# MLA attention: softmax blocks transposed by DMA as scaled fp16 high/low halves, with new PSUM banks, pools and a deeper score pipeline

A Trainium2 kernel in Tile, reviewed for correctness before it was run.

## The reference

~~~python
import math
import jax, jax.numpy as jnp
from jax import lax
import numpy as np
D_MODEL = 1024
BATCH = 1
SEQ = 1024
DEPTH = 2
CHUNK = 64
Q_BLOCK = 128
N_MIXERS = 2
N_A = (DEPTH + 1) // 2
N_B = DEPTH // 2
MLA_HEADS = 8
MLA_NOPE = 128
MLA_ROPE = 64
MLA_V = 128
MLA_Q_RANK = 384
MLA_KV_RANK = 256
MLA_IN = MLA_Q_RANK + MLA_KV_RANK + MLA_ROPE
ROPE_THETA = 10000.0
DIFF_HEADS = 8
DIFF_HEAD_DIM = 64
DIFF_V = 2 * DIFF_HEAD_DIM
DIFF_IN = 3 * DIFF_HEADS * 2 * DIFF_HEAD_DIM
D_FF = -(-8 * D_MODEL // (3 * 256)) * 256
ALPHA = (2 * DEPTH) ** 0.25
BETA = (8 * DEPTH) ** -0.25
LN_EPS = 1e-5
RMS_EPS = 1e-6
NEG_BIG = -1e30
kernel_name = "hybrid_mla_diffattn_deepnorm_encoder"
def _layernorm(x, g, b):
    x32 = x.astype(jnp.float32)
    mu = jnp.mean(x32, axis=-1, keepdims=True)
    var = jnp.mean(jnp.square(x32 - mu), axis=-1, keepdims=True)
    y = (x32 - mu) * lax.rsqrt(var + LN_EPS) * g.astype(jnp.float32) + b.astype(jnp.float32)
    return y.astype(x.dtype)
def _rmsnorm(x, g):
    x32 = x.astype(jnp.float32)
    y = x32 * lax.rsqrt(jnp.mean(jnp.square(x32), axis=-1, keepdims=True) + RMS_EPS)
    return (y * g.astype(jnp.float32)).astype(x.dtype)
def _chunk_mask(q_start, seq):
    q_idx = q_start + jnp.arange(Q_BLOCK)
    k_idx = jnp.arange(seq)
    return (k_idx[None, :] // CHUNK) <= (q_idx[:, None] // CHUNK)
def _rope_tables(seq, dtype):
    inv_freq = ROPE_THETA ** (-jnp.arange(0, MLA_ROPE, 2, dtype=jnp.float32) / MLA_ROPE)
    ang = jnp.arange(seq, dtype=jnp.float32)[:, None] * inv_freq[None, :]
    return jnp.cos(ang).astype(dtype), jnp.sin(ang).astype(dtype)
def _apply_rope(x, cos, sin):
    x1, x2 = jnp.split(x, 2, axis=-1)
    return jnp.concatenate([x1 * cos - x2 * sin, x1 * sin + x2 * cos], axis=-1)
def _to_blocks(t, n_blocks):
    b = t.shape[0]
    t = t.reshape((b, n_blocks, Q_BLOCK) + t.shape[2:])
    return jnp.moveaxis(t, 1, 0)
def _from_blocks(t):
    t = jnp.moveaxis(t, 0, 1)
    return t.reshape((t.shape[0], t.shape[1] * t.shape[2]) + t.shape[3:])
def _mla_mixer(x, w_in, g_q, g_kv, w_uq, w_ukv, w_o):
    b, s, _ = x.shape
    h = x @ w_in
    c_q, c_kv, k_rope = jnp.split(h, [MLA_Q_RANK, MLA_Q_RANK + MLA_KV_RANK], axis=-1)
    c_q = _rmsnorm(c_q, g_q)
    c_kv = _rmsnorm(c_kv, g_kv)
    q = (c_q @ w_uq).reshape(b, s, MLA_HEADS, MLA_NOPE + MLA_ROPE)
    q_nope, q_rope = q[..., :MLA_NOPE], q[..., MLA_NOPE:]
    kv = (c_kv @ w_ukv).reshape(b, s, MLA_HEADS, MLA_NOPE + MLA_V)
    k_nope, v = kv[..., :MLA_NOPE], kv[..., MLA_NOPE:]
    cos, sin = _rope_tables(s, x.dtype)
    q_rope = _apply_rope(q_rope, cos[:, None, :], sin[:, None, :])
    k_rope = _apply_rope(k_rope, cos, sin)
    scale = (MLA_NOPE + MLA_ROPE) ** -0.5
    n_blocks = s // Q_BLOCK
    def block(args):
        i, qn_b, qr_b = args
        logits = (jnp.einsum('bqhd,bkhd->bhqk', qn_b, k_nope, preferred_element_type=jnp.float32)
                  + jnp.einsum('bqhd,bkd->bhqk', qr_b, k_rope, preferred_element_type=jnp.float32))
        logits = jnp.where(_chunk_mask(i * Q_BLOCK, s), logits * scale, NEG_BIG)
        p = jax.nn.softmax(logits, axis=-1)
        o = jnp.einsum('bhqk,bkhd->bqhd', p.astype(v.dtype), v, preferred_element_type=jnp.float32)
        return o.astype(x.dtype)
    o = lax.map(block, (jnp.arange(n_blocks), _to_blocks(q_nope, n_blocks), _to_blocks(q_rope, n_blocks)))
    o = _from_blocks(o).reshape(b, s, MLA_HEADS * MLA_V)
    return o @ w_o
def _diff_mixer(x, w_in, lam_q1, lam_k1, lam_q2, lam_k2, g_sub, w_o, lambda_init):
    b, s, _ = x.shape
    qk_w = DIFF_HEADS * 2 * DIFF_HEAD_DIM
    h = x @ w_in
    q, k, v = jnp.split(h, [qk_w, 2 * qk_w], axis=-1)
    q = q.reshape(b, s, DIFF_HEADS, 2, DIFF_HEAD_DIM)
    k = k.reshape(b, s, DIFF_HEADS, 2, DIFF_HEAD_DIM)
    v = v.reshape(b, s, DIFF_HEADS, DIFF_V)
    f32 = jnp.float32
    lam = (jnp.exp(jnp.sum(lam_q1.astype(f32) * lam_k1.astype(f32)))
           - jnp.exp(jnp.sum(lam_q2.astype(f32) * lam_k2.astype(f32))) + lambda_init)
    slopes = jnp.exp2(-8.0 * jnp.arange(1, DIFF_HEADS + 1, dtype=f32) / DIFF_HEADS)
    scale = DIFF_HEAD_DIM ** -0.5
    n_blocks = s // Q_BLOCK
    k_pos = jnp.arange(s)
    def block(args):
        i, q_b = args
        q_pos = i * Q_BLOCK + jnp.arange(Q_BLOCK)
        dist = jnp.abs(q_pos[:, None] - k_pos[None, :]).astype(f32)
        logits = jnp.einsum('bqhmd,bkhmd->bmhqk', q_b, k, preferred_element_type=f32) * scale
        logits = logits - slopes[:, None, None] * dist
        logits = jnp.where(_chunk_mask(i * Q_BLOCK, s), logits, NEG_BIG)
        p = jax.nn.softmax(logits, axis=-1)
        a = p[:, 0] - lam * p[:, 1]
        o = jnp.einsum('bhqk,bkhe->bqhe', a.astype(v.dtype), v, preferred_element_type=f32)
        return o.astype(x.dtype)
    o = lax.map(block, (jnp.arange(n_blocks), _to_blocks(q, n_blocks)))
    o = _from_blocks(o)
    o = _rmsnorm(o, g_sub) * (1.0 - lambda_init)
    return o.reshape(b, s, DIFF_HEADS * DIFF_V) @ w_o
def _swiglu(x, w_gu, w_down):
    gate, up = jnp.split(x @ w_gu, 2, axis=-1)
    return (jax.nn.silu(gate) * up) @ w_down
def setup_inputs(seed: int = 0) -> dict:
    key = jax.random.key(seed)
    ks = jax.random.split(key, 24)
    n = jax.random.normal
    f = jnp.float32
    d = D_MODEL
    return {
        "x": n(ks[0], (BATCH, SEQ, d), f),
        "mla_w_in": n(ks[1], (N_A, d, MLA_IN), f) * d ** -0.5,
        "mla_g_q": 1.0 + 0.02 * n(ks[2], (N_A, MLA_Q_RANK), f),
        "mla_g_kv": 1.0 + 0.02 * n(ks[3], (N_A, MLA_KV_RANK), f),
        "mla_w_uq": n(ks[4], (N_A, MLA_Q_RANK, MLA_HEADS * (MLA_NOPE + MLA_ROPE)), f) * MLA_Q_RANK ** -0.5,
        "mla_w_ukv": n(ks[5], (N_A, MLA_KV_RANK, MLA_HEADS * (MLA_NOPE + MLA_V)), f) * MLA_KV_RANK ** -0.5,
        "mla_w_o": n(ks[6], (N_A, MLA_HEADS * MLA_V, d), f) * (MLA_HEADS * MLA_V) ** -0.5 * BETA,
        "diff_w_in": n(ks[7], (N_B, d, DIFF_IN), f) * d ** -0.5,
        "diff_lam_q1": 0.1 * n(ks[8], (N_B, DIFF_HEAD_DIM), f),
        "diff_lam_k1": 0.1 * n(ks[9], (N_B, DIFF_HEAD_DIM), f),
        "diff_lam_q2": 0.1 * n(ks[10], (N_B, DIFF_HEAD_DIM), f),
        "diff_lam_k2": 0.1 * n(ks[11], (N_B, DIFF_HEAD_DIM), f),
        "diff_g_sub": 1.0 + 0.02 * n(ks[12], (N_B, DIFF_V), f),
        "diff_w_o": n(ks[13], (N_B, DIFF_HEADS * DIFF_V, d), f) * (DIFF_HEADS * DIFF_V) ** -0.5 * BETA,
        "ln_mix_g": 1.0 + 0.02 * n(ks[14], (DEPTH, d), f),
        "ln_mix_b": 0.02 * n(ks[15], (DEPTH, d), f),
        "ffn_w_gu": n(ks[16], (DEPTH, d, 2 * D_FF), f) * d ** -0.5,
        "ffn_w_down": n(ks[17], (DEPTH, D_FF, d), f) * D_FF ** -0.5 * BETA,
        "ln_ffn_g": 1.0 + 0.02 * n(ks[18], (DEPTH, d), f),
        "ln_ffn_b": 0.02 * n(ks[19], (DEPTH, d), f),
    }
def reference(x, mla_w_in, mla_g_q, mla_g_kv, mla_w_uq, mla_w_ukv, mla_w_o,
              diff_w_in, diff_lam_q1, diff_lam_k1, diff_lam_q2, diff_lam_k2, diff_g_sub, diff_w_o,
              ln_mix_g, ln_mix_b, ffn_w_gu, ffn_w_down, ln_ffn_g, ln_ffn_b):
    h = x
    for i in range(DEPTH):
        j = i // N_MIXERS
        if i % N_MIXERS == 0:
            mix = _mla_mixer(h, mla_w_in[j], mla_g_q[j], mla_g_kv[j], mla_w_uq[j], mla_w_ukv[j], mla_w_o[j])
        else:
            lambda_init = 0.8 - 0.6 * math.exp(-0.3 * i)
            mix = _diff_mixer(h, diff_w_in[j], diff_lam_q1[j], diff_lam_k1[j], diff_lam_q2[j], diff_lam_k2[j],
                              diff_g_sub[j], diff_w_o[j], lambda_init)
        h = _layernorm(ALPHA * h + mix, ln_mix_g[i], ln_mix_b[i])
        h = _layernorm(ALPHA * h + _swiglu(h, ffn_w_gu[i], ffn_w_down[i]), ln_ffn_g[i], ln_ffn_b[i])
    return h
_drawn_inputs = setup_inputs
def setup_inputs(seed=0):
    import zlib
    import numpy as np
    out = dict(_drawn_inputs(seed))
    spreads = {}
    factors = {'mla_g_q': 8.0, 'mla_g_kv': 8.0, 'diff_lam_k1': 8.0, 'diff_lam_q2': 8.0, 'diff_g_sub': 8.0}
    for name, (base, spread) in spreads.items():
        noise = np.random.default_rng([zlib.crc32(name.encode()), seed]).standard_normal(out[name].shape)
        drawn = base * np.exp(spread * noise) if base else spread * noise
        out[name] = __import__('jax').numpy.asarray(drawn.astype(out[name].dtype))
    for name, factor in factors.items():
        out[name] = (out[name] * factor).astype(out[name].dtype)
    return out
~~~

## The kernel before

This version passed the check below.

Parts that the change does not touch are left out, as marked.

~~~python
import itertools
import math
from contextlib import ExitStack
import concourse.bass as bass
import concourse.tile as tile
from concourse import mybir
from concourse._compat import with_exitstack
F32 = mybir.dt.float32
F32R = mybir.dt.float32r
AF = mybir.ActivationFunctionType
ALU = mybir.AluOpType
PSUM = bass.MemoryType.PSUM
DRAM = bass.MemoryType.DRAM
P = 128
S = 1024
D = 1024
NTB = S // P
KD = D // P
H = 8
RQ = 384
RKV = 256
NQ = RQ // P
NKV = RKV // P
ROPE = 64
DFF = 2816
NFF = DFF // P
ALPHA = 4.0 ** 0.25
LN_EPS = 1e-5
RMS_EPS = 1e-6
MLA_SCALE = float(192.0 ** -0.5)
LAMBDA_INIT = 0.8 - 0.6 * math.exp(-0.3)
BIGF = 3.0e38
PS_BUFS = (4, 2, 2)
PS_BUFS_A = (2, 3, 3)
PS_BUFS_B = (3, 2, 2, 1)
LAG = 5
LINE = (
    (0, 0), (0, 1), (0, 2), (1, 0), (1, 1), (1, 2), (0, 3), (2, 0), (2, 1), (2, 2), (1, 3), (0, 4), (0, 5), (2, 3), (1, 4),
    (1, 5), (2, 4), (3, 0), (3, 1), (3, 2), (2, 5), (3, 3), (3, 4), (3, 5),
)
LAST_ORDER = (6, 7, 4, 5, 2, 3, 0, 1)
# ... lines 42 to 74 left out
):
    nc = tc.nc
    V, A, G, T = nc.vector, nc.scalar, nc.gpsimd, nc.tensor
    cp = ctx.enter_context(tc.tile_pool(name="cp", bufs=1, side="right"))
    cst = cp.tile([P, 48], F32, tag="cst", name="cst")
    ones = cp.tile([P, P], F32R, tag="ones", name="ones")
    ident = cp.tile([P, P], F32, tag="ident", name="ident")
    cp.tile([P, 200], F32, tag="edge", name="edge")
    sp = ctx.enter_context(tc.tile_pool(name="sp", bufs=8))
    base = ctx.enter_context(tc.tile_pool(name="base", bufs=1))
    base.tile([P, 48], F32, tag="pad", name="pad")
    wp = ctx.enter_context(tc.tile_pool(name="wp", bufs=3))
    big = ctx.enter_context(tc.tile_pool(name="big", bufs=6))
    ps, ps_bufs, ps_stack = None, None, None
    def banks(name, bufs):
# ... lines 90 to 93 left out
        ps = ps_stack.enter_context(tc.tile_pool(name=name, bufs=1, space=PSUM, reuse_waits="tile"))
    banks("ps0", PS_BUFS_A)
    dr = ctx.enter_context(tc.tile_pool(name="dr", bufs=1, space=DRAM))
    mhalf = cst[:, 0:2]
    V.memset(mhalf, -0.5)
    mean = wp.tile([P, P], F32, tag="wr", name="mean", bufs=2)
    V.memset(mean, 1.0 / P)
    idle = ps.tile([P, 512], F32, tag="s", bufs=PS_BUFS_A[0], name="idle")
# ... lines 102 to 107 left out
    def big_tile(name, dt=F32R):
        return big.tile([P, 2, 1024], dt, tag="big", name=name)
    def ps_s(name):
        return ps.tile([P, 512], F32, tag="s", bufs=ps_bufs[0], name=name)
    def ps_m(name):
        return ps.tile([P, 512], F32, tag="m", bufs=ps_bufs[1], name=name)
    def ps_t(name):
        return ps.tile([P, 512], F32, tag="t", bufs=ps_bufs[2], name=name)
    def ps_o(name):
        return ps.tile([P, 512], F32, tag="o", bufs=ps_bufs[3], name=name) if len(ps_bufs) > 3 else ps_m(name)
    def small(name, n=1, tag="small", bufs=22):
        return sp.tile([P, 2], F32, tag=tag, name=name, bufs=bufs)[:, :n]
    def load_w(src, cols, name, hi=None, lo=None, eng=None, raw=None, ins=False):
        if raw is None:
            raw = wp.tile([P, 1024], F32, tag="wr", bufs=2, name=f"r_{name}")
        ends["load"] = nc.sync.dma_start(raw[:, :cols], src).ins
        if hi is None:
            hi = wp.tile([P, 1024], F32R, tag="wh", name=f"h_{name}")
            lo = wp.tile([P, 1024], F32R, tag="wl", name=f"l_{name}")
        ends["hi"] = A.copy(hi[:, :cols], raw[:, :cols]).ins
        j = (eng or G).tensor_tensor(lo[:, :cols], raw[:, :cols], f32(hi[:, :cols]), ALU.subtract)
        ends["low"] = j.ins
        return (hi, j.ins) if ins else (hi, lo)
    def mm3(ps_out, pairs):
        n = len(pairs)
# ... lines 133 to 138 left out
    def bcast_row(pool, src, n, name, tag, queue=None):
        t = pool.tile([P, n], F32, tag=tag, name=name, bufs=1)
        ends.setdefault("rows", []).append((queue or nc.gpsimd).dma_start(t, src.partition_broadcast(P)).ins)
        return t
    def behind(i, j):
        tc.add_manual_dep(
            i, j.name,
            mybir.DependencyInfo(mybir.DependencyClass.NoSync, mybir.DependencyReason.DATA),
            reason="kept in program order",
        )
    def layer_norm(z, sums, junk, y, g, b, name, dst, n=1):
        nmu, ssq, ve, rs = (
            small(f"{t}_{name}", 2, t if n > 1 else "small", 4 if n > 1 else 22) for t in ("nmu", "ssq", "ve", "rs")
        )
        V.tensor_scalar(nmu[:, 0:1], sums[:, 0:1], sums[:, 1:2], -1.0 / (32 * D), ALU.add, ALU.mult)
        order = [V.tensor_scalar(nmu[:, 1:2], sums[:, 0:1], sums[:, 1:2], -1.0 / D, ALU.add, ALU.mult).ins]
        squares = [
            A.activation(
                junk[i], z[:, i * 512:(i + 1) * 512], AF.Square,
                bias=nmu[:, 0:1], scale=1.0 / 32, accum_out=ssq[:, i:i + 1],
            )
            for i in range(2)
        ]
        centred = V.scalar_tensor_tensor(y, z, nmu[:, 1:2], g, ALU.add, ALU.mult)
        ve, rs = ve[:, :1], rs[:, :1]
        order += [centred.ins, V.tensor_scalar(ve, ssq[:, 0:1], ssq[:, 1:2], LN_EPS, ALU.add, ALU.add).ins]
        scaled = G.tensor_tensor(rs, ve, mhalf[:, 0:1], ALU.pow)
        for i in range(n):
            c = slice(i * D // n, (i + 1) * D // n)
            order.append(V.scalar_tensor_tensor(y[:, c], y[:, c], rs, b[:, c], ALU.mult, ALU.add).ins)
            nc.sync.dma_start(dst[:, c], y[:, c])
        ends["ln"] = order
        return squares[0].ins, centred.ins, scaled.ins
    def to_xT(y, xT, tb, name, where):
        hf, c = tb // 4, (tb % 4) * P
        for kq in range(0, KD, 4):
            pt = where[kq // 4](f"xTp_{name}_{kq}")
            for k in range(4):
                tr(pt[:, k * P:(k + 1) * P], y[:, (kq + k) * P:(kq + k + 1) * P])
            pv = pt.rearrange("p (k t) -> p k t", k=4)
            hi = xT[0][hf][:, kq:kq + 4, c:c + P]
            lo = xT[1][hf][:, kq:kq + 4, c:c + P]
            A.copy(hi, pv)
            V.tensor_tensor(lo, pv, f32(hi), ALU.subtract)
    def new_xT(pool, name):
        t = {
            (p, hf): pool.tile([P, KD, 512], F32R, tag=f"xT{p}{hf}", name=f"xT{p}{hf}_{name}")
# ... lines 186 to 189 left out
    def softmax_block(lp, q_pass, s_bias, i, scale, name, sm=None):
# ... lines 191 to 193 left out
        l = lp.tile([P, 1024], F32, tag="l", name=f"l_{name}")
        mx = BIGF
        for b in range(nb):
            s = ps_s(f"s_{name}_{b}")
            ks = slice(b * w, (b + 1) * w)
            for j, (lh, rh) in enumerate(q_pass):
                T.matmul(s[:, :w], lh, rh[:, ks], start=(j == 0), stop=(j == len(q_pass) - 1))
            bv = s_bias[:, 896 - P * i + b * w:896 - P * i + (b + 1) * w]
            m = small(f"mx_{name}_{b}")
            V.tensor_tensor_reduce(l[:, ks], s[:, :w], bv, -scale, mx, ALU.add, ALU.min, m)
            mx = m
        whole = sm is None
        if whole:
            sm = small(f"sm_{name}")
        ends["exp"] = A.activation(l[:, :n], l[:, :n], AF.Exp, bias=mx, scale=-1.0, accum_out=sm).ins
        if not whole:
            return l
        r = small(f"r_{name}")
        V.reciprocal(r, sm)
        return l, r
    def transpose_block(ptp, pts, l, i, name):
        qc = (i % 2) * P
        for jq in range(i // 4 + 1):
            nj = min(4, i + 1 - 4 * jq)
            pt = ps_t(f"pt_{name}_{jq}")
            for jj in range(nj):
                j = 4 * jq + jj
                tr(pt[:, jj * P:(jj + 1) * P], l[:, j * P:(j + 1) * P])
            for jp in range(2 * jq, 2 * jq + (nj + 1) // 2):
                n = min(2, i + 1 - 2 * jp)
                if i % 2 == 0:
                    pts[jp] = tuple(
                        ptp.tile([P, 2, 256], F32R, tag=f"pt{c}", name=f"pt{c}_{name}_{jp}") for c in "hl"
                    )
                src = pt[:, (jp % 2) * 256:(jp % 2) * 256 + n * P].rearrange("p (j q) -> p j q", j=n)
                hv, lv = (t[:, :n, qc:qc + P] for t in pts[jp])
                ends["pth"] = A.copy(hv, src).ins
                ends["ptl"] = V.tensor_tensor(lv, src, f32(hv), ALU.subtract).ins
    def pv_group(pts, g, v_of, name):
        po = ps_o(f"o_{name}")
        nj = 2 * g + 2
        for j in range(nj):
            hi, lo = pts[j // 2]
            vh, vl = v_of(j)
            c = slice(P, 256) if j == nj - 1 else slice(0, 256)
            first, last = j == 0, j == nj - 1
            for a, b, st, sp_ in ((vh, hi, first, False), (vh, lo, False, False), (vl, hi, False, last)):
                T.matmul(po[:, c], a, b[:, j % 2, c], start=st, stop=sp_, skip_group_check=True)
        return po
    def attention(score, turn, mix, fill, la, hp):
        blocks = [(h, i) for h in range(H - 1) for i in range(NTB)] + [(H - 1, i) for i in LAST_ORDER]
        for fn in fill.get(-1, ()):
            fn()
        for b in range(la):
            score(*blocks[b])
        for b, (h, i) in enumerate(blocks):
            if b and i % 2 == 0:
                mix(blocks[b - 1][0], blocks[b - 1][1] // 2)
            if b + la < len(blocks):
                with tc.high_priority(hp[0]):
                    score(*blocks[b + la])
            with tc.high_priority(hp[1]):
                turn(h, i)
            for fn in fill.get(b, ()):
                fn()
        mix(blocks[-1][0], blocks[-1][1] // 2)
    def out_proj(side, w_o, o_dram, x_src, x_dst, lng, lnb, xo):
        with tc.tile_pool(name="op0", bufs=2, side=side, reuse_waits="tile") as pool:
# ... lines 262 to 264 left out
            for h in range(H):
                dst = ()
                if h in (0, 1, 2, 3, 7):
                    t = big_tile(f"wo0_{h}")
                    dst = (t[:, 0], t[:, 1])
                elif h == 6:
                    t = pool.tile([P, 2, D], F32R, tag=f"wo{h}", name=f"wo0_{h}", bufs=1)
                    dst = (t[:, 0], t[:, 1])
                if h < H - 2:
                    wo.append(load_w(w_o[h], 1024, f"wo0_{h}", *dst))
                    continue
                raw = wp.tile([P, 1024], F32, tag="wr", bufs=2, name=f"r_wo0_{h}")
                nc.sync.dma_start(raw, w_o[h])
                wo.append(dst)
                if h == H - 2:
                    behind(A.copy(dst[0], raw).ins, ends["exp"])
                    behind(G.tensor_tensor(dst[1], raw, f32(dst[0]), ALU.subtract).ins, ends["norm"])
            prev = None
            for tb in LAST_ORDER:
                nm = f"a0_{tb}"
                of = pool.tile([P, H, P], F32, tag="of", name=f"of_{nm}", bufs=2)
                src = o_dram[tb // 2][:, :, (tb % 2) * P:(tb % 2) * P + P]
                nc.sync.dma_start(of, src.rearrange("h p q -> p h q"))
                ot = pool.tile([P, 2, D], F32R, tag="oh", name=f"oh_{nm}").rearrange("p a (h q) -> p a h q", h=H)
                oh, ol = ot[:, 0], ot[:, 1]
                first = tb == LAST_ORDER[0]
                for hs in (slice(0, 4), slice(4, 8)) if first else (slice(0, 8),):
                    i = A.copy(oh[:, hs], of[:, hs]).ins
                    j = V.tensor_tensor(ol[:, hs], of[:, hs], f32(oh[:, hs]), ALU.subtract).ins
                    if first:
                        behind(i, ends["pth"])
                        behind(j, ends["ptl"])
                if first:
                    behind(A.copy(wo[-1][0], raw).ins, i)
                    behind(V.tensor_tensor(wo[-1][1], raw, f32(wo[-1][0]), ALU.subtract).ins, j)
                zy = pool.tile([P, 2, D], F32, tag="zy", name=f"zy_{nm}")
                z, y = zy[:, 0], zy[:, 1]
                nc.sync.dma_start(z, x_src[tb * P:(tb + 1) * P, :])
                sums = small(f"sum_{nm}", 2)
                junk = []
                for nh in range(2):
# ... lines 306 to 309 left out
                    V.scalar_tensor_tensor(
                        z[:, c], z[:, c], ALPHA, m, ALU.mult, ALU.add, accum_out=sums[:, nh:nh + 1]
                    )
                if tb == LAST_ORDER[-1]:
# ... lines 314 to 319 left out
    class OutProj:
        HEADS = H - 2
        def __init__(self, side, w_dr, o_dram, o_here, x_src, x_dst, scale):
            self.st = ExitStack()
            self.pool = self.st.enter_context(tc.tile_pool(name="op1", bufs=2, side=side, reuse_waits="tile"))
            self.o_dram, self.o_here, self.x_src, self.x_dst, self.scale = o_dram, o_here, x_src, x_dst, scale
            self.oh, self.z, self.sums, self.m = {}, {}, {}, {}
            for tb in LAST_ORDER[:2]:
                self.of(tb)
            self.wo = []
            for h in range(H):
                if h < self.HEADS:
                    t = self.pool.tile([P, 2, D], F32, tag=f"wo{h}", name=f"wo1_{h}", bufs=1)
                    nc.sync.dma_start(t, w_dr[h])
                    t = t.bitcast(F32R)
                    self.wo.append((t[:, 0], t[:, 1]))
                else:
                    t = [wp.tile([P, D], F32, tag=f"w{p}", name=f"w{p}o1_{h}") for p in "hl"]
                    for p in range(2):
                        nc.sync.dma_start(t[p], w_dr[h][:, p])
                    self.wo.append([x.bitcast(F32R) for x in t])
        def turned(self, tb, after=None):
# ... lines 342 to 344 left out
            of = (wp if k < 4 else self.pool).tile(
# ... lines 346 to 349 left out
            if tb == LAST_ORDER[0]:
                hl = [wp.tile([P, D], F32R, tag=f"w{p}", name=f"o{p}_{nm}") for p in "hl"]
            else:
                if first:
                    t = self.pool.tile([P, 2, D], F32R, tag="oh", name=f"oh_{nm}", bufs=1)
# ... lines 355 to 359 left out
        def of(self, tb):
# ... lines 361 to 365 left out
            if first:
                self.z[tb] = self.pool.tile([P, D], F32, tag=f"z{tb}", name=f"z_{nm}", bufs=1)
# ... lines 368 to 379 left out
        def product(self, tb, nh, heads, stop):
# ... lines 381 to 386 left out
            for h in heads:
                for a, w in ((oh, 0), (oh, 1), (ol, 0)):
# ... lines 389 to 391 left out
                    )
        def added(self, tb, nh, scale, last):
            z, c = self.z[tb], slice(nh * 512, nh * 512 + 512)
            kw = {"accum_out": self.sums[tb][:, nh:nh + 1]} if last else {}
# ... lines 396 to 450 left out
    def new_x(pools, name):
        xo = {}
        for kh in range(2):
            xo[kh, 0] = [
                pools[0].tile([P, 4, 512], F32R, tag=f"x{p}{kh}", name=f"x{p}{kh}_{name}", bufs=1) for p in "hl"
            ]
        for tag, pool, keys in (("ra", pools[1], ((1, 0), (1, 1))), ("rb", pools[2], ((0, 0), (0, 1)))):
            for kh, th in keys:
                xo["r", kh, th] = pool.tile([P, 4, 512], F32, tag=tag, name=f"xr{kh}{th}_{name}", bufs=2)
        return xo
    def split(dst, src, eng):
        hi, lo = dst
        A.copy(hi, src)
        return eng.tensor_tensor(lo, src, f32(hi), ALU.subtract).ins
    turns = {"op": 0}
    def op_unit(src, eng, name, tags=("wh", "wl"), pool=None):
# ... lines 467 to 469 left out
        t = where.tile([P, 2, 512], F32R, tag=tag, name=f"op_{name}", bufs=6 if pool is where else 3)
        turns["hi"] = A.copy(t[:, 0], src).ins
        turns["last"] = eng.tensor_tensor(t[:, 1], src, f32(t[:, 0]), ALU.subtract).ins
        return t
    def swap(side):
        return "left" if side == "right" else "right"
    def ffn(side, xo, xst, pending, layer, x_src, x_dst, lng, lnb, next_x, spare=()):
        nm = f"f{layer}"
        groups = ((0, 4), (4, 8), (8, 10), (10, 11))
        h_dr = [dr.tile([7, P, b - a, 512], F32, name=f"h_dr{layer}_{a}") for a, b in groups]
        xst[2].close()
        st = ExitStack()
        pool = st.enter_context(tc.tile_pool(name=f"ff{layer}", bufs=1, side=side, reuse_waits="tile"))
        pool4 = st.enter_context(tc.tile_pool(name=f"ft{layer}", bufs=1, side=swap(side), reuse_waits="tile"))
# ... lines 484 to 487 left out
        pg_dr = dr.tile([npre // 2, P, 4, 512], F32, name=f"pg_dr{layer}")
# ... lines 489 to 507 left out
        def load_pre(n, eng):
            if n % 2 == 0:
                pg[n // 2] = big_tile(f"pg{layer}_{n}", F32).rearrange("p a (b c) -> p (a b) c", b=2)
            t = wp.tile([P, 2, 512], F32, tag="wr", name=f"gp{layer}_{n}", bufs=2)
# ... lines 512 to 521 left out
        def prepare(n, pr):
# ... lines 523 to 536 left out
            if pr == "7":
                s3 = wp.tile([P, 2, 512], F32, tag="wr", name=f"s3_{layer}_{n}", bufs=2)[:, 0]
# ... lines 539 to 592 left out
        def new_tmp(n):
# ... lines 594 to 596 left out
            tmp[n] = pool_a.tile([P, 4, 512], F32, tag="ra", name=f"tmp{layer}_{n}", bufs=2)
# ... lines 598 to 635 left out
        for key, where in (("t2", pool), ("t1", pool), ("b22", pool), ("t3", pool), ("t4", pool4)):
            xs[key] = [
                where.tile([P, 4, 512], F32R, tag=f"{key}{p}", name=f"{key}{p}_{nm}") for p in "hl"
# ... lines 639 to 679 left out
        pool = st.enter_context(tc.tile_pool(name=f"fd{layer}", bufs=1, side=side, reuse_waits="tile"))
        stx = ExitStack()
        poolh = stx.enter_context(tc.tile_pool(name=f"fh{layer}", bufs=2, side=swap(side), reuse_waits="tile"))
        poolx = stx.enter_context(tc.tile_pool(name=f"fx{layer}", bufs=1, side=swap(side), reuse_waits="tile"))
# ... lines 684 to 687 left out
        tt = {
            j: poolx.tile([P, 2, 512], F32, tag=f"tt{j}", name=f"tt{layer}_{j}")
            for j in (range(11) if swap(side) == "left" else reversed(range(11)))
        }
        chain, in_order, banks_read, w_low = [], [], [], []
        def load_down(dst, src):
            i = nc.sync.dma_start(dst, src).ins
            if in_order or len(chain) == 5:
                behind(i, chain[-1])
            chain.append(i)
        def from_h(s, name, tags=tags, late=False):
            for gi, (j0, j1) in enumerate(thirds):
                r = poolh.tile([P, 4, 512], F32, tag="rawh", name=f"rh{layer}_{name}_{gi}")
# ... lines 701 to 739 left out
        def t4():
# ... lines 741 to 751 left out
            for j in range(11):
                r = ready[j][0]
                t = poolx.tile([P, 2, 512], F32R, tag=f"tt{j}", name=f"wt4{layer}_{j}")
# ... lines 755 to 773 left out
        def rows(half, tb):
            return tb + 4 - 4 * half
        def added(half, cs, o, tb, acc=None, scale=1.0):
            n = rows(half, tb)
            banks_read.append(V.scalar_tensor_tensor(
# ... lines 779 to 806 left out
        for tb in range(4):
            z[tb] = pool.tile([P, D], F32, tag="zd", name=f"z{layer}_{tb}", bufs=4)
        for tb in range(4, 8):
            z[tb] = pool.tile([P, D], F32, tag="zu", name=f"z{layer}_{tb}", bufs=4)
# ... lines 811 to 866 left out
        else:
# ... lines 868 to 877 left out
            junk = wp.tile([P, 2, 512], F32, tag="wr", name=f"junk_{nm}", bufs=2)
# ... lines 879 to 893 left out
    o_dr = [[dr.tile([H, P, 256], F32, name=f"o_dr{l}_{g}") for g in range(4)] for l in range(2)]
    wo_dr = [dr.tile([P, 2, D], F32, name=f"wo_dr{h}") for h in range(H)]
    xs_dr = [dr.tile([S, D], F32, name=f"xs_dr{l}") for l in range(3)]
    lat4 = [[big_tile(f"c{p}{hf}").rearrange("p a (b t) -> p (a b) t", b=2) for hf in range(2)] for p in range(2)]
    ast = ExitStack()
    krp = ast.enter_context(tc.tile_pool(name="krp", bufs=1))
    lat2 = [big_tile("ck_hi"), krp.tile([P, 2, S], F32R, tag="cklo", name="ck_lo")]
# ... lines 901 to 905 left out
    early = ast.enter_context(tc.tile_pool(name="a1e", bufs=1))
    ba, cos, sin = (early.tile([P, S], F32, tag=n, name=n) for n in ("ba", "cos", "sin"))
    with tc.tile_pool(name="a0", bufs=2, side="right") as pool:
        xs, win = {}, []
        def load_x(tb, k0=0, k1=KD, queue=None):
            if tb not in xs:
                xs[tb] = [
                    pool.tile([P, D], dt, tag=tag, name=f"{tag}_{tb}", bufs=2 if tag == "x" else 3)
# ... lines 914 to 920 left out
        def load_w_in(k, n=1):
            hi = pool.tile([P, 704], F32R, tag=f"wih{k}", name=f"wih{k}", bufs=1)
            lo = pool.tile([P, 704], F32R, tag=f"wil{k}", name=f"wil{k}", bufs=1)
            raw = pool.tile([P, 704], F32, tag="wraw", name=f"wraw{k}", bufs=5)
            win.append((hi, lo))
            if n == 1:
                load_w(w_in_a[k], 704, f"win{k}", hi, lo, V, raw)
                return
            for c in (slice(0, 384), slice(384, 704)):
                nc.sync.dma_start(raw[:, c], w_in_a[k][:, c])
                behind(A.copy(hi[:, c], raw[:, c]).ins, ends["xh"])
                V.tensor_tensor(lo[:, c], raw[:, c], f32(hi[:, c]), ALU.subtract)
        load_x(0, 0, 2, nc.scalar)
        load_w_in(0, 2)
# ... lines 935 to 941 left out
        ends["win"] = ends["load"]
        behind(nc.sync.dma_start(ident, c_ident).ins, ends["win"])
        behind(A.copy(ones, mean).ins, ends["hi"])
        kt = pool.tile([P, NTB, P], F32, tag="kt", name="kt", bufs=1)
        late = [nc.sync.dma_start(kt, c_krope).ins]
        gq, gk = (bcast_row(pool, src, n, t, t, nc.sync) for src, n, t in ((g_q, RQ, "gq"), (g_kv, RKV, "gk")))
        for i in late + ends["rows"][-2:]:
            behind(i, ends["win"])
        def project(tbs):
            ms = [(ps_m(f"hq{tb}"), ps_t(f"hk{tb}")) for tb in tbs]
            for k in range(KD):
                kc = slice(k * P, (k + 1) * P)
                wh, wl = win[k]
                for tb, (hq, hk) in zip(tbs, ms):
                    _, xh, xl = xs[tb]
                    for lh, w, st, sp_ in (
                        (xh, wh, k == 0, False), (xh, wl, False, False), (xl, wh, False, k == KD - 1)
                    ):
                        T.matmul(hq[:, :384], lh[:, kc], w[:, 0:384], start=st, stop=sp_)
                        T.matmul(hk[:, :320], lh[:, kc], w[:, 384:704], start=st, stop=sp_)
            return ms
        def latents(tb, hq, hk):
            junk = pool.tile([P, 384], F32, tag="junk", name=f"junk{tb}")
            ssq = small(f"ssq{tb}", 2)
            A.activation(junk, hq[:, :384], AF.Square, accum_out=ssq[:, 0:1])
            A.activation(junk[:, :256], hk[:, :256], AF.Square, accum_out=ssq[:, 1:2])
            ve = small(f"cve{tb}", 2)
            V.tensor_scalar(ve[:, 0:1], ssq[:, 0:1], 1.0 / RQ, RMS_EPS, ALU.mult, ALU.add)
            V.tensor_scalar(ve[:, 1:2], ssq[:, 1:2], 1.0 / RKV, RMS_EPS, ALU.mult, ALU.add)
            rs = small(f"crs{tb}", 2)
            G.tensor_tensor(rs, ve, mhalf, ALU.pow)
            cn = pool.tile([P, 768], F32, tag="cn", name=f"cn{tb}")
            ra = pool.tile([P, 64], F32, tag="ra", name=f"ra{tb}")
            rb = pool.tile([P, 64], F32, tag="rb", name=f"rb{tb}")
            V.tensor_tensor(ra, hk[:, 256:320], kt[:, tb, 0:64], ALU.mult)
            V.tensor_tensor(rb[:, 0:32], hk[:, 288:320], kt[:, tb, 64:96], ALU.mult)
            V.tensor_tensor(rb[:, 32:64], hk[:, 256:288], kt[:, tb, 96:128], ALU.mult)
            V.tensor_tensor(cn[:, 640:704], ra, rb, ALU.add)
            V.tensor_tensor(cn[:, 704:768], ra, rb, ALU.add)
            V.scalar_tensor_tensor(cn[:, :384], hq[:, :384], rs[:, 0:1], gq, ALU.mult, ALU.mult)
            V.scalar_tensor_tensor(cn[:, 384:640], hk[:, :256], rs[:, 1:2], gk, ALU.mult, ALU.mult)
            return cn
        def turn_c(tb, cn):
            hf, c, tcs = tb // 4, slice((tb % 4) * P, (tb % 4) * P + P), slice(tb * P, tb * P + P)
            for k0, nk, dst in ((0, 4, [t[hf][:, :, c] for t in lat4]), (4, 2, [t[:, :, tcs] for t in lat2])):
                pc = ps_s(f"cp{tb}_{k0}")
                for k in range(nk):
                    tr(pc[:, k * P:(k + 1) * P], cn[:, (k0 + k) * P:(k0 + k + 1) * P])
                src = pc[:, :nk * P].rearrange("p (k t) -> p k t", k=nk)
                A.copy(dst[0], src)
                V.tensor_tensor(dst[1], src, f32(dst[0]), ALU.subtract)
        done = []
        for tbs in ((0, 1), (2,), (3,), (4,), (5,), (6,), (7,)):
# ... lines 995 to 1004 left out
    def constants():
        nc.gpsimd.dma_start(gs, g_sub)
        V.tensor_scalar(gs, gs, 1.0 - LAMBDA_INIT, None, ALU.mult)
        t = wp.tile([P, 5, 64], F32, tag="wr", name="lv", bufs=2)
        for i, src in enumerate((lam_q1, lam_k1, lam_q2, lam_k2)):
            nc.gpsimd.dma_start(t[:, i], src.partition_broadcast(P))
        dots = t[:, 4, :2]
        for i in range(2):
            V.tensor_tensor(t[:, 2 * i], t[:, 2 * i], t[:, 2 * i + 1], ALU.mult)
            V.tensor_reduce(dots[:, i:i + 1], t[:, 2 * i], mybir.AxisListType.X, ALU.add)
        A.activation(dots, dots, AF.Exp)
        V.tensor_tensor(nlam, dots[:, 1:2], dots[:, 0:1], ALU.subtract)
        V.tensor_scalar(nlam, nlam, -LAMBDA_INIT, None, ALU.add)
    with ast as st:
        pool = st.enter_context(tc.tile_pool(name="a1", bufs=2, reuse_waits="tile"))
        vp = st.enter_context(tc.tile_pool(name="a1v", bufs=12, side="right", reuse_waits="tile"))
        lp = st.enter_context(tc.tile_pool(name="a1l", bufs=4, side="right", reuse_waits="tile"))
        ptp = st.enter_context(tc.tile_pool(name="a1p", bufs=5, side="right", reuse_waits="tile"))
        for t, src in ((cos, c_cos), (sin, c_sin), (ba, c_bias_a)):
            behind(nc.sync.dma_start(t, src).ins, ends["win"])
        vt, qr, qn, kn, wts, lt, pts = {}, {}, {}, {}, {}, {}, {}
        def q_rope(pr, hf):
            if hf == 0:
                wts["p", pr] = load_w(w_a2[pr], 896, f"wa2_{pr}")
# ... lines 1029 to 1036 left out
            ra = early.tile([P, 512], F32, tag="qra", name=f"qra{pr}_{hf}")
            rb = early.tile([P, 512], F32, tag="qrb", name=f"qrb{pr}_{hf}")
            V.tensor_tensor(ra, m, cos[:, hs], ALU.mult)
            for a, b in ((0, 32), (32, 0), (64, 96), (96, 64)):
                V.tensor_tensor(rb[a:a + 32, :], m[b:b + 32, :], sin[b:b + 32, hs], ALU.mult)
            G.tensor_tensor(ra, ra, rb, ALU.add)
            q0 = pool.tile([P, 512], F32R, tag="qr0", name=f"qr0_{pr}_{hf}", bufs=3)
            q1 = pool.tile([P, 512], F32R, tag="qr1", name=f"qr1_{pr}_{hf}", bufs=3)
            A.copy(q0[0:64, :], ra[0:64, :])
            V.tensor_tensor(q0[64:128, :], ra[0:64, :], f32(q0[0:64, :]), ALU.subtract)
            A.copy(q1[64:128, :], ra[64:128, :])
            V.tensor_tensor(q1[0:64, :], ra[64:128, :], f32(q1[64:128, :]), ALU.subtract)
            qr[2 * pr, hf] = q0
            qr[2 * pr + 1, hf] = q1
        def values(pr, tb):
# ... lines 1052 to 1058 left out
            vh = vp.tile([P, 256], F32R, tag="vh", name=f"vh{pr}_{tb}")
            vl = vp.tile([P, 256], F32R, tag="vl", name=f"vl{pr}_{tb}")
            A.copy(vh, m[:, :256])
            V.tensor_tensor(vl, m[:, :256], f32(vh), ALU.subtract)
            vt[pr, tb] = (vh, vl)
        def q_nope(h, hf):
# ... lines 1065 to 1073 left out
            qh = pool.tile([P, 512], F32R, tag="qh", name=f"qh{h}_{hf}", bufs=3)
            ql = pool.tile([P, 512], F32R, tag="ql", name=f"ql{h}_{hf}", bufs=3)
            A.copy(qh, m)
            V.tensor_tensor(ql, m, f32(qh), ALU.subtract)
            qn[h, hf] = (qh, ql)
        def k_nope(h, hf):
            wh, wl = wts["h", h]
            if hf == 0:
                kn[h] = tuple(pool.tile([P, S], F32R, tag=f"kn{p}", name=f"kn{p}_{h}") for p in range(2))
# ... lines 1083 to 1086 left out
            mm3(m, [(wh[:, (3 + k) * P:(4 + k) * P], wl[:, (3 + k) * P:(4 + k) * P],
                     lat(0, NQ + k, t0, 512), lat(1, NQ + k, t0, 512)) for k in range(NKV)])
            A.copy(kh[:, hs], m)
            V.tensor_tensor(kl[:, hs], m, f32(kh[:, hs]), ALU.subtract)
        def score_a(h, i):
            hf, c = i // 4, slice((i % 4) * P, (i % 4) * P + P)
            (qh, ql), (kh, kl), qq = qn[h, hf], kn[h], qr[h, hf]
            l, r = softmax_block(
                lp,
                [(qh[:, c], kh), (qh[:, c], kl), (ql[:, c], kh), (qq[:, c], kr1), (qq[:, c], kr2)],
                ba, i, MLA_SCALE, f"a{h}_{i}",
            )
            n = (i + 1) * P
            ends["norm"] = G.tensor_scalar(l[:, :n], l[:, :n], r, 1.0, ALU.mult, ALU.mult).ins
            lt[h, i] = l
        def turn_a(h, i):
            transpose_block(ptp, pts.setdefault((h, i // 2), {}), lt.pop((h, i)), i, f"a{h}_{i}")
        def mix_a(h, g):
            hc = slice((h % 2) * P, (h % 2) * P + P)
            po = pv_group(pts.pop((h, g)), g, lambda j: tuple(v[:, hc] for v in vt[h // 2, j]), f"a{h}_{g}")
            ob = vp.tile([P, 256], F32, tag="ob", name=f"ob{h}_{g}", bufs=2)
            A.copy(ob, po[:, :256])
            nc.sync.dma_start(o_dr[0][g][h], ob)
        fill = {}
        def at(slot, fn, *args):
            fill.setdefault(slot, []).append(lambda: fn(*args))
        for fn, args in ((q_rope, (0, 0)), (q_nope, (0, 0)), (k_nope, (0, 0))):
            at(-1, fn, *args)
        for slot, tbs in ((0, (0, 1)), (2, (2, 3)), (3, (4, 5)), (4, (6, 7))):
# ... lines 1116 to 1126 left out
                at(b + 7, q_rope, h // 2, 1)
            at(b + 1, q_nope, h, 0)
            at(b + 2, k_nope, h, 0)
            at(b + (6 if h < H - 1 else 4), q_nope, h, 1)
            at(b + (7 if h < H - 1 else 5), k_nope, h, 1)
        at(12, constants)
        attention(score_a, turn_a, mix_a, fill, 2, (0, 0))
    banks("ps2", PS_BUFS)
    def x_pools(name, side):
        stacks = [ExitStack() for _ in range(3)]
        pools = [
            x.enter_context(tc.tile_pool(name=f"{n}{name}", bufs=1, side=side, reuse_waits="tile"))
            for x, n in zip(stacks, ("xo", "xa", "xb"))
# ... lines 1140 to 1142 left out
    def next_x():
        pool = xst.enter_context(tc.tile_pool(name="xp0", bufs=1, side="right", reuse_waits="tile"))
        wts["v", 0] = [load_w(w_b_v[0, kh], 1024, f"wbv0_{kh}") for kh in range(2)]
        return new_xT(pool, "f0")
    xo, stacks = x_pools("m0", "right")
    pending = out_proj("left", w_o_a, o_dr[0], x, xs_dr[0], ln_mix_g[0], ln_mix_b[0], xo)
    def split_wo(h, c):
        cs = slice(c * 512, c * 512 + 512)
        raw = wp.tile([P, 1024], F32, tag="wr", name=f"pwo{h}_{c}", bufs=2)[:, :512]
        nc.sync.dma_start(raw, w_o_b[h][:, cs])
        nc.sync.dma_start(wo_dr[h][:, :, cs], f32(op_unit(raw, V, f"pwo{h}_{c}")))
    xT, rest, normed = ffn(
        "left", xo, stacks, pending, 0, xs_dr[0], xs_dr[1], ln_ffn_g[0], ln_ffn_b[0], next_x,
        [lambda h=h, c=c: split_wo(h, c) for h in range(H) for c in range(2)],
    )
    banks("ps3", PS_BUFS_B)
    with ExitStack() as st:
        lp = st.enter_context(tc.tile_pool(name="b1l", bufs=5, reuse_waits="tile"))
        pool = st.enter_context(tc.tile_pool(name="b1", bufs=2, reuse_waits="tile"))
        ptp = st.enter_context(tc.tile_pool(name="b1p", bufs=4, reuse_waits="tile"))
        bb = pool.tile([P, S], F32, tag="bb", name="bb", bufs=1)
        nc.sync.dma_start(bb, c_bias_b)
        vt, lt, pts, sqs, q_slot = {}, {}, {}, {}, {}
        qt = [big_tile(f"bq{j}") for j in range(2)]
        kt = [big_tile(f"bk{j}") for j in range(2)]
        ob = big_tile("bo", F32)
        q_hi = [qt[0][:, 0], qt[0][:, 1], qt[1][:, 0]]
        q_lo = [qt[1][:, 1]] + [pool.tile([P, S], F32R, tag=f"ql{j}", name=f"ql{j}", bufs=1) for j in range(2)]
# ... lines 1171 to 1176 left out
        def values_b(pr, tb):
# ... lines 1178 to 1188 left out
            vh = pool.tile([P, 256], F32R, tag="vh", name=f"bvh{pr}_{tb}", bufs=10)
            vl = pool.tile([P, 256], F32R, tag="vl", name=f"bvl{pr}_{tb}", bufs=10)
            i = A.copy(vh, m[:, :256])
            j = V.tensor_tensor(vl, m[:, :256], f32(vh), ALU.subtract)
            vt[pr, tb] = (vh, vl)
            return i.ins, j.ins
        def proj_b(h, which, hf):
# ... lines 1196 to 1202 left out
            mm3(m, [(wh[:, k * P:k * P + P], wl[:, k * P:k * P + P], xT[0][hf][:, k, :], xT[1][hf][:, k, :])
                    for k in range(KD)])
            sc = float(2.0 ** (h + 1) / 8.0)
            if which == 0:
                j = 2 * h + (hf if h < H - 1 else 1 - hf)
                q2, ql = q_slot[h, hf] = q_hi[j % 3], q_lo[j % 3]
                for mp in range(2):
                    a = slice(mp * 64, mp * 64 + 64)
                    b = slice(64 - mp * 64, 128 - mp * 64)
                    qh = q2[:, mp * 512:mp * 512 + 512]
                    A.activation(qh[a], m[a, :], AF.Copy, scale=sc)
                    V.scalar_tensor_tensor(
                        ql[a, mp * 512:mp * 512 + 512], m[a, :], sc, f32(qh[a]), ALU.mult, ALU.subtract
                    )
                    nc.gpsimd.dma_start(qh[b], qh[a])
            else:
                for mp in range(2):
                    a = slice(mp * 64, mp * 64 + 64)
                    b = slice(64 - mp * 64, 128 - mp * 64)
                    k = kt[h % 2][:, mp]
                    i = A.copy(k[a, hs], m[a, :]).ins
                    if (h, hf, mp) == (H - 1, 0, 1):
                        behind(ends["exp"], i)
# ... lines 1226 to 1254 left out
        def norm_b(h, g0=0, g1=4):
            t = lp.tile([P, S], F32, tag="l", name=f"sq{h}_{g0}")
# ... lines 1257 to 1339 left out
def kernel(**inputs):
# ... lines 1341 to 1409 left out
    for name, v in arrays.items():
        v = cc(v)
        dram[f"in_{name}"] = v
        args.append(nc.dram_tensor(f"in_{name}", v.shape, mybir.dt.from_np(v.dtype), kind="ExternalInput").ap())
    args.append(nc.dram_tensor("out_0_dram", (S, D), F32, kind="ExternalOutput").ap())
# ... lines 1415 to 1419 left out
~~~

## The change

The MLA attention stops transposing softmax blocks on TensorE through PSUM. Each normalised block is scaled by 2^15, split into an fp16 high part and an fp16 remainder, and both halves are turned in one DMA transpose. ScalarE and GpSimd widen the result to F32R for the value matmuls, and the scale is removed when the output leaves PSUM. The freed PSUM banks go to scores and outputs, and scores run three blocks ahead to cover the DMA latency.

~~~diff
--- before.py
+++ after.py
@@ -6,8 +6,9 @@
 from concourse import mybir
 from concourse._compat import with_exitstack
 F32 = mybir.dt.float32
 F32R = mybir.dt.float32r
+F16 = mybir.dt.float16
 AF = mybir.ActivationFunctionType
 ALU = mybir.AluOpType
 PSUM = bass.MemoryType.PSUM
 DRAM = bass.MemoryType.DRAM
@@ -31,8 +32,10 @@
 LAMBDA_INIT = 0.8 - 0.6 * math.exp(-0.3)
 BIGF = 3.0e38
 PS_BUFS = (4, 2, 2)
 PS_BUFS_A = (2, 3, 3)
+PS_BUFS_A1 = (3, 3, 0, 2)
+PSCALE = float(2 ** 15)
 PS_BUFS_B = (3, 2, 2, 1)
 LAG = 5
 LINE = (
     (0, 0), (0, 1), (0, 2), (1, 0), (1, 1), (1, 2), (0, 3), (2, 0), (2, 1), (2, 2), (1, 3), (0, 4), (0, 5), (2, 3), (1, 4),
@@ -228,26 +231,47 @@
                 src = pt[:, (jp % 2) * 256:(jp % 2) * 256 + n * P].rearrange("p (j q) -> p j q", j=n)
                 hv, lv = (t[:, :n, qc:qc + P] for t in pts[jp])
                 ends["pth"] = A.copy(hv, src).ins
                 ends["ptl"] = V.tensor_tensor(lv, src, f32(hv), ALU.subtract).ins
+    def turn_by_dma(dst, src, i):
+        n = 2 * (i + 1)
+        t = dst.rearrange("p (n q) -> p n q", q=P)[:, :n]
+        nc.sync.dma_start_transpose(t, src[:, :n * P])
+        return t.rearrange("p (a j) q -> p a j q", a=2)
+    def operands(ptp, pts, t, i, name):
+        qc = (i % 2) * P
+        for jp in range(i // 2 + 1):
+            n = min(2, i + 1 - 2 * jp)
+            if i % 2 == 0:
+                x = ptp.tile([P, 2, 2, 256], F32R, tag="pt", name=f"pt_{name}_{jp}")
+                pts[jp] = (x[:, 0], x[:, 1], x)
+            dst, src = pts[jp][2][:, :, :n, qc:qc + P], t[:, :, 2 * jp:2 * jp + n]
+            if jp in (1, 2):
+                G.tensor_copy(dst, src)
+            else:
+                ends["pth"] = A.copy(dst, src).ins
     def pv_group(pts, g, v_of, name):
         po = ps_o(f"o_{name}")
         nj = 2 * g + 2
         for j in range(nj):
-            hi, lo = pts[j // 2]
+            hi, lo = pts[j // 2][:2]
             vh, vl = v_of(j)
             c = slice(P, 256) if j == nj - 1 else slice(0, 256)
             first, last = j == 0, j == nj - 1
             for a, b, st, sp_ in ((vh, hi, first, False), (vh, lo, False, False), (vl, hi, False, last)):
                 T.matmul(po[:, c], a, b[:, j % 2, c], start=st, stop=sp_, skip_group_check=True)
         return po
-    def attention(score, turn, mix, fill, la, hp):
+    def attention(score, turn, mix, fill, la, hp, send=None):
         blocks = [(h, i) for h in range(H - 1) for i in range(NTB)] + [(H - 1, i) for i in LAST_ORDER]
         for fn in fill.get(-1, ()):
             fn()
         for b in range(la):
             score(*blocks[b])
+        if send:
+            send(*blocks[0])
         for b, (h, i) in enumerate(blocks):
+            if send and b + 1 < len(blocks):
+                send(*blocks[b + 1])
             if b and i % 2 == 0:
                 mix(blocks[b - 1][0], blocks[b - 1][1] // 2)
             if b + la < len(blocks):
                 with tc.high_priority(hp[0]):
@@ -1014,13 +1038,15 @@
             V.tensor_reduce(dots[:, i:i + 1], t[:, 2 * i], mybir.AxisListType.X, ALU.add)
         A.activation(dots, dots, AF.Exp)
         V.tensor_tensor(nlam, dots[:, 1:2], dots[:, 0:1], ALU.subtract)
         V.tensor_scalar(nlam, nlam, -LAMBDA_INIT, None, ALU.add)
+    banks("ps1", PS_BUFS_A1)
     with ast as st:
         pool = st.enter_context(tc.tile_pool(name="a1", bufs=2, reuse_waits="tile"))
         vp = st.enter_context(tc.tile_pool(name="a1v", bufs=12, side="right", reuse_waits="tile"))
-        lp = st.enter_context(tc.tile_pool(name="a1l", bufs=4, side="right", reuse_waits="tile"))
-        ptp = st.enter_context(tc.tile_pool(name="a1p", bufs=5, side="right", reuse_waits="tile"))
+        lp = st.enter_context(tc.tile_pool(name="a1l", bufs=3, side="right", reuse_waits="tile"))
+        ptp = st.enter_context(tc.tile_pool(name="a1p", bufs=4, side="right", reuse_waits="tile"))
+        hp = st.enter_context(tc.tile_pool(name="a1h", bufs=1, side="right", reuse_waits="tile"))
         for t, src in ((cos, c_cos), (sin, c_sin), (ba, c_bias_a)):
             behind(nc.sync.dma_start(t, src).ins, ends["win"])
         vt, qr, qn, kn, wts, lt, pts = {}, {}, {}, {}, {}, {}, {}
         def q_rope(pr, hf):
@@ -1096,18 +1122,26 @@
                 [(qh[:, c], kh), (qh[:, c], kl), (ql[:, c], kh), (qq[:, c], kr1), (qq[:, c], kr2)],
                 ba, i, MLA_SCALE, f"a{h}_{i}",
             )
             n = (i + 1) * P
-            ends["norm"] = G.tensor_scalar(l[:, :n], l[:, :n], r, 1.0, ALU.mult, ALU.mult).ins
-            lt[h, i] = l
+            r2 = small(f"r2a{h}_{i}")
+            V.tensor_scalar(r2, r, PSCALE, None, ALU.mult)
+            t = hp.tile([P, 2 * S], F16, tag="h16", name=f"h16_{h}_{i}", bufs=2)
+            ends["norm"] = G.tensor_scalar(t[:, :n], l[:, :n], r2, 1.0, ALU.mult, ALU.mult).ins
+            ends["ptl"] = V.scalar_tensor_tensor(
+                t[:, n:2 * n], l[:, :n], r2, t[:, :n], ALU.mult, ALU.subtract).ins
+            lt[h, i] = t
+        def send_a(h, i):
+            t = hp.tile([P, 2 * S], F16, tag="t16", name=f"t16_{h}_{i}", bufs=3)
+            lt[h, i] = turn_by_dma(t, lt[h, i], i)
         def turn_a(h, i):
-            transpose_block(ptp, pts.setdefault((h, i // 2), {}), lt.pop((h, i)), i, f"a{h}_{i}")
+            operands(ptp, pts.setdefault((h, i // 2), {}), lt.pop((h, i)), i, f"a{h}_{i}")
         def mix_a(h, g):
             hc = slice((h % 2) * P, (h % 2) * P + P)
             po = pv_group(pts.pop((h, g)), g, lambda j: tuple(v[:, hc] for v in vt[h // 2, j]), f"a{h}_{g}")
             ob = vp.tile([P, 256], F32, tag="ob", name=f"ob{h}_{g}", bufs=2)
-            A.copy(ob, po[:, :256])
-            nc.sync.dma_start(o_dr[0][g][h], ob)
+            A.activation(ob, po[:, :256], AF.Copy, scale=1.0 / PSCALE)
+            nc.scalar.dma_start(o_dr[0][g][h], ob)
         fill = {}
         def at(slot, fn, *args):
             fill.setdefault(slot, []).append(lambda: fn(*args))
         for fn, args in ((q_rope, (0, 0)), (q_nope, (0, 0)), (k_nope, (0, 0))):
@@ -1129,9 +1163,9 @@
             at(b + 2, k_nope, h, 0)
             at(b + (6 if h < H - 1 else 4), q_nope, h, 1)
             at(b + (7 if h < H - 1 else 5), k_nope, h, 1)
         at(12, constants)
-        attention(score_a, turn_a, mix_a, fill, 2, (0, 0))
+        attention(score_a, turn_a, mix_a, fill, 3, (0, 0), send_a)
     banks("ps2", PS_BUFS)
     def x_pools(name, side):
         stacks = [ExitStack() for _ in range(3)]
         pools = [
~~~

## The check

The check is the build for the chip, then a run in the instruction-level simulator with its race detector on. The run must end, and the outputs must be finite and agree with the reference within bounds. The ways it can end:

A. it passes
B. a data race: two accesses to the same memory (SBUF, PSUM or DRAM) that nothing orders, a PSUM bank conflict among them
C. a semaphore race: a wait that different increments can meet, or an increment or clear that is not ordered with a wait and can change what the wait sees
D. deadlock or hang: instructions wait on each other for ever, whether the build finds the cycle, the simulator stops, or the run times out
E. NaN or inf turns up in an output or on the way
F. wrong values: finite, but they differ from the reference by more than the check allows
G. a read of memory that was never written or still holds another tile's data, or an access out of bounds
H. the build refuses the kernel: no space, an operand or instruction that the hardware rules do not allow, or a check of the builder such as low-precision accumulation
I. the chip stops the program with an error

## The review, before the run

**Checked and found safe**

- Layout. `t[:, :n]` holds the high part and `t[:, n:2 * n]` the low part. `turn_by_dma` turns 2(i+1) column blocks, and `"p (a j) q -> p a j q"` with a=2 separates them again.
- `operands`. For even i the last `jp` has n=1, so `x[:, :, 1, 0:128]` stays unwritten. `pv_group` reads only `slice(P, 256)` for the last j, so the hole is never read.
- Numerics. p·2^15 is at most 32768, below fp16's maximum. Two 11-bit parts keep about 22 bits. `scale=1.0 / PSCALE` undoes the scale exactly.
- PSUM. (3, 3, 0, 2) makes 8 banks. No visible attention code still uses tag `t`, but the bodies of the projections are partly hidden.
- `ptp`, 4 slots. One group needs at most 4 tiles, and `mix` of the old group is emitted before `turn` of the new one.
- `h16`, 2 slots. Block 2 needs block 0's slot before `send(*blocks[0])` appears in the code. That DMA is ready on another queue and can be scheduled first. In steady state, `send(b+1)` precedes `score(b+3)`. `t16` with 3 slots also suffices.
- `NoSync` edges. The last `ends["pth"]` comes from jp=0, an ACT copy. `ends["ptl"]` is on VectorE and `ends["norm"]` on GpSimd, so each matches the engine of its user in `out_proj`.
- Transposes. All are issued from `nc.sync`, so there is one transposing stream, and no two transposing streams are in flight together, which the DMA page of the Trainium skill forbids. The dtype is 2-byte and the destination is SBUF.

**SBUF space**

`lp` drops from 16 to 12 KiB and `ptp` from 20 to 16. `hp` adds 8 + 12 KiB, so the net is +12 KiB per partition. Visible pools already came to about 208 KiB. Whether this fits depends on hidden allocation settings. The trimmed `lp` and `ptp` suggest it was fitted.

**Least trusted: lookahead 3 against the unchanged `fill` table**

In `attention`, iteration b emits `score(*blocks[b + la])` before `fill.get(b)`. A projection needed by block k must therefore sit in slot k − la − 1 or earlier. Moving `la` from 2 to 3 moves every deadline of what `score` reads one slot earlier, and no `at(...)` line changed.

The last head starts with i=6 because of `LAST_ORDER`. Its first block is 56 and needs the second half of the keys at once. The table has `at(b + (7 if h < H - 1 else 5), k_nope, h, 1)`. The definition of `b` is hidden, but 8(h−1) is the natural value. It also explains the special case: 48 + 5 = 53, exactly the last legal slot for la=2.

With la=3, `score_a(7, 6)` is emitted in iteration 53, ahead of that iteration's fill:

- `qn[7, 1]` exists from slot 52.
- `kn[7]` exists from slot 50, when `k_nope(7, 0)` created the tuple. No Python lookup fails.
- Only columns 0:512 of `kn[7]` have been written.
- The score needs 896 key columns, so its matmuls read 512:896 with no earlier writer in the code.

Tile takes dependencies in code order. It cannot make this read wait for the later copies in `k_nope(7, 1)`; those become writes after the read. With `bufs=2` the slot last held `kn[5]`, so the simulator should refuse the read as another tile's bytes.

Head 0 has the same exposure. `score_a(0, 4)` is now emitted in iteration 1, before fill 1. The visible `values` slots are 0, 2, 3, 4, so slot 1 probably holds some of the (0, 1) projections. If `k_nope(0, 1)` is there, columns 512:640 are unwritten. If `q_nope(0, 1)` or `q_rope(0, 1)` is there, the lookup fails while the kernel is being built.

Ordinary later heads keep slack: `k_nope(h, 1)` sits at 8h−1 and `score(h, 4)` is emitted at 8h+1.

**Chances:** A 14%, B 4%, C 1%, D 6%, E 3%, F 5%, G 46%, H 20%, I 1%.

Forecast: G

## The result

The version read memory that it had not written, or went out of bounds.

~~~text
RuntimeError: Attempt to read data for sbuf tensor kn0_0_962 (id: 138) accessed memory that's potentially conflicting with
  - xh_7_791 (line 937, id: 117)
~~~

## The repair

A later version passed the same check. Against the failing version:

~~~diff
--- before.py
+++ after.py
@@ -1145,30 +1145,30 @@
         def at(slot, fn, *args):
             fill.setdefault(slot, []).append(lambda: fn(*args))
         for fn, args in ((q_rope, (0, 0)), (q_nope, (0, 0)), (k_nope, (0, 0))):
             at(-1, fn, *args)
         for slot, tbs in ((0, (0, 1)), (2, (2, 3)), (3, (4, 5)), (4, (6, 7))):
             for tb in tbs:
                 at(slot, values, 0, tb)
         at(0, q_rope, 0, 1)
         at(0, q_nope, 0, 1)
-        at(1, k_nope, 0, 1)
+        at(0, k_nope, 0, 1)
         for h in range(1, H):
             b = 8 * (h - 1)
             if h % 2 == 0:
                 at(b + 2, q_rope, h // 2, 0)
                 for slot, tb in ((3, 0), (4, 1), (6, 2), (7, 3), (8, 4), (8, 5), (9, 6), (11, 7)):
                     at(b + slot, values, h // 2, tb)
                 at(b + 7, q_rope, h // 2, 1)
             at(b + 1, q_nope, h, 0)
             at(b + 2, k_nope, h, 0)
-            at(b + (6 if h < H - 1 else 4), q_nope, h, 1)
-            at(b + (7 if h < H - 1 else 5), k_nope, h, 1)
+            at(b + (6 if h < H - 1 else 3), q_nope, h, 1)
+            at(b + (7 if h < H - 1 else 4), k_nope, h, 1)
         at(12, constants)
         attention(score_a, turn_a, mix_a, fill, 3, (0, 0), send_a)
     banks("ps2", PS_BUFS)
     def x_pools(name, side):
         stacks = [ExitStack() for _ in range(3)]
         pools = [
             x.enter_context(tc.tile_pool(name=f"{n}{name}", bufs=1, side=side, reuse_waits="tile"))
             for x, n in zip(stacks, ("xo", "xa", "xb"))
         ]
~~~

## Which parts matter

Each of these was run through the same check:

- only the part of the repair at lines 1154 to 1154 (from `at(1, k_nope, 0, 1)`) of the failing version: read memory that it had not written, or went out of bounds, as before
- only the part of the repair at lines 1164 to 1165 (from `at(b + (6 if h < H - 1 else 4), q_nope, h, 1)`) of the failing version: read memory that it had not written, or went out of bounds, as before

## Why

The fault is that `attention(score_a, turn_a, mix_a, fill, 3, (0, 0), send_a)` raised the lookahead from 2 to 3 while the `fill` table kept its old slots. In iteration b, `attention` emits `score(*blocks[b + la])` before it runs `fill.get(b, ())`. What block k reads, for k ≥ la, must therefore be written by slot k − la − 1 at the latest. With la=2 that was slot k − 3. With la=3 it is slot k − 4.

**Head 0.** The failing version had `at(1, k_nope, 0, 1)`, which writes columns 512:1024 of `kn[0]`.

- Block 4 is `(0, 4)` and needs n = 5·128 = 640 key columns.
- With la=2 it was emitted in iteration 2, after fill 1.
- With la=3 it is emitted in iteration 1, before fill 1.

At that point only `k_nope(0, 0)` has run, so columns 512:640 have no earlier writer in the code. Blocks 0 to 3 stay within 512 columns, and block 5 comes in iteration 2, after fill 1. Block 4 is therefore the only one of head 0 that reads too early.

The message fits this. `kn0_0` is the high half of head 0's keys, which the first matmul pass `(qh[:, c], kh)` reads. `xh_7` is named as a tile of the pool `a0`, which closed before `a1` opened, so its bytes were still in place.

**Head 7.** Here b = 48. `LAST_ORDER` starts with i=6, so block 56 needs 896 columns at once. `at(b + (7 if h < H - 1 else 5), k_nope, h, 1)` puts the write in slot 53. Block 56 is scored in iteration 53, ahead of that fill. Columns 512:896 are unwritten by `kn[7]`, in a slot that, with `bufs=2`, last held `kn[5]`.

Tile takes dependencies in code order. The later copies in `k_nope` become writes after the read, not producers for it.

**The repair.** `at(0, k_nope, 0, 1)` puts head 0's write in fill 0, before iteration 1. `at(b + (7 if h < H - 1 else 4), k_nope, h, 1)` puts head 7's write in slot 52, before iteration 53. Each part run alone still failed with the same kind of error, so there are two independent early reads and both parts are needed. This is a cure: the keys now exist when the scores read them, and no check is loosened.

The move of `q_nope` from b + 4 to b + 3 goes from slot 52 to 51. Slot 52 already meets the deadline for block 56, so the count gives this line no part in the fault. It was not run apart from the `k_nope` line.

The fp16 split, the DMA transpose, the new pools and the PSUM banks are unchanged in the version that passed, so none of them had to be mended. The other heads keep slack: `k_nope(h, 1)` sits in slot 8h − 1, and block `(h, 4)` is scored in iteration 8h + 1.

**Not settled.** The messages of the two partial runs are not printed, so the head-7 tile pair is inferred from the count and `bufs=2`, not seen. The split of `n` into `nb` windows of `w` is left out, but any split of 640 reaches past column 512.

## On a chip

The fault would do harm on a chip: TensorE would take whatever bytes lie in those key columns, for example those left from `xh_7` or from `kn[5]`, as keys that the mask allows, and the attention output would be wrong without an error. This rests on the code's emission order; no chip run is shown.

## The review in hindsight

The review was right in letter and cause. The deciding step was to read the loop order and turn it into a rule: "A projection needed by block k must therefore sit in slot k − la − 1 or earlier", followed by the remark that "no `at(...)` line changed".

It then tested the rule on the head whose blocks run out of order and found slot 53 against a deadline of 52. The partial run that repairs only head 0 still failed, which agrees with that count.

The tool's message came from the other place. The review put head 0 second and left it conditional: "If `k_nope(0, 1)` is there, columns 512:640 are unwritten." That line was left out of what it could read, and the columns it named follow from the line now shown.

It also saw that `kn[7]` already exists as a tuple from slot 50, so Python raises no error and the fault appears only as a read of bytes that were not written. That separates G from a build failure.

## What to carry to other kernels

When a software pipeline's lookahead changes, recompute the deadline of every producer placed by a fixed slot number: here one more block of lookahead moved each deadline of what `score` reads one slot earlier. Check the first trips and any unit that runs in a different order separately, since both had zero slack here while the middle heads had room. When a tile is filled in halves, its existence in a Python dictionary does not show that the columns being read have been written.
